# A change to a kernel

A Trainium2 kernel in raw Bass. Each change is traced through the code before it is run; then its result is given, and at the end why.

## The inputs

From the reference program:

~~~python
D_MODEL = 1024
BATCH = 1
SEQ = 256
DEPTH = 1
GRID_W = 64
CTX_LEN = 256
N_MIXERS = 2
MIXER_GDN = 0
MIXER_POOL = 1
N_DIRS = 2
GDN_HEADS = 8
GDN_HEAD_DIM = 128
GDN_KEY_DIM = GDN_HEADS * GDN_HEAD_DIM
GDN_VALUE_DIM = GDN_HEADS * GDN_HEAD_DIM
GDN_QKV_DIM = 2 * GDN_KEY_DIM + GDN_VALUE_DIM
GDN_AB_DIM = N_DIRS * 2 * GDN_HEADS
GDN_PROJ_DIM = GDN_QKV_DIM + GDN_VALUE_DIM + GDN_AB_DIM
CONV_W = 5
CHUNK = 64
POOL_WINDOWS = (2, 4, 8, 16)
POOL_GROUPS = len(POOL_WINDOWS)
POOL_GROUP_DIM = D_MODEL // POOL_GROUPS
N_EXPERTS = 16
EC_CAPACITY_FACTOR = 2
D_EXPERT = 2048
N_MOD = 6
RMS_EPS = 1e-6
DEPTH_2 = 2
Q_BLOCK = 128
D_RNN = 1024
N_RNN_BLOCKS = 8
RNN_BLOCK = D_RNN // N_RNN_BLOCKS
CONV_WIDTH = 4
LRU_C = 8.0
N_HEADS = 16
HEAD_DIM = 64
D_ATTN = N_HEADS * HEAD_DIM
D_FF = 2816
EPS = 1e-6
N_BRANCH = 2
OFF_LRU_X = 0
OFF_LRU_G = OFF_LRU_X + D_RNN
OFF_Q = OFF_LRU_G + D_RNN
OFF_K = OFF_Q + D_ATTN
OFF_V = OFF_K + D_ATTN
OFF_F = OFF_V + D_ATTN
def setup_inputs(seed=0):
    out = dict(first_inputs(seed))
    for name, value in second_inputs(seed + 1).items():
        if name != "x":
            out[name + "_2"] = value
    return out
def setup_inputs(seed=0):
    import zlib
    import numpy as np
    out = dict(_drawn_inputs(seed))
    spreads = {}
    factors = {'ctx': 4.091,
     'c_ctx': 8.0,
     'b_mod': 2.801,
     'norm_mix_g': 8.0,
     'norm_ffn_g': 8.0,
     'gdn_o_gain': 8.0,
     'g_ffn1_2': 4.462,
     'g_mix_2': 4.825,
     'b_gate_2': 8.0,
     'conv_b_2': 2.822,
     'b_a_2': 26.841,
     'b_x_2': 8.0,
     'g_q_2': 8.0,
     'g_k_2': 8.0,
     'g_ffn2_2': 5.088}
    for name, (base, spread) in spreads.items():
        noise = np.random.default_rng([zlib.crc32(name.encode()), seed]).standard_normal(out[name].shape)
        drawn = base * np.exp(spread * noise) if base else spread * noise
        out[name] = __import__('jax').numpy.asarray(drawn.astype(out[name].dtype))
    for name, factor in factors.items():
        out[name] = (out[name] * factor).astype(out[name].dtype)
    return out
~~~

## The kernel

This version passes the check below. Parts that the changes do not touch are left out, as marked.

~~~python
import math
from contextlib import ExitStack
import concourse.bass as bass
from concourse import mybir
ALU = mybir.AluOpType
ACT = mybir.ActivationFunctionType
F32 = mybir.dt.float32
AX_X = mybir.AxisListType.X
P = 128
D = 1024
KC = D // P
T = 256
# ... lines 13 to 15 left out
EXPERTS = 16
# ... lines 17 to 19 left out
NRE = 10
# ... lines 21 to 26 left out
AH = 16
# ... lines 28 to 42 left out
class Signals:
    def __init__(self, nc, ctx, stage, per_turn):
        self.per = per_turn
        self.sem = {n: ctx.enter_context(nc.semaphore(f"{stage}_{n}")) for n in per_turn}
# ... lines 47 to 55 left out
class Turns:
    def __init__(self, nc, ctx, stage, per_turn):
        self.per = per_turn
        self.sem = {n: ctx.enter_context(nc.semaphore(f"{stage}_{n}")) for n in per_turn}
# ... lines 60 to 68 left out
def first_block_mixer(nc, env, ctx, tiles):
    a = env.inputs
    def sb(name, shape):
        return tiles.enter_context(nc.sbuf_tensor(name, shape, F32))
# ... lines 73 to 133 left out
    fs_out = nc.dram_tensor("blocks_out", (4, 2, 64, 1024), F32, kind="Internal").ap()
    s_vec = ctx.enter_context(nc.semaphore("small_loaded"))
    s_x = ctx.enter_context(nc.semaphore("x_loaded"))
    s_ab = ctx.enter_context(nc.semaphore("ab_loaded"))
    s_mod = ctx.enter_context(nc.semaphore("w_mod_late_loaded"))
    s_w = [ctx.enter_context(nc.semaphore(f"w_head_{n}_loaded")) for n in "qkvz"]
    s_wo = [ctx.enter_context(nc.semaphore(f"w_out_{n}_loaded")) for n in range(2)]
    s_fsw = ctx.enter_context(nc.semaphore("blocks_written"))
    s_fsr = ctx.enter_context(nc.semaphore("blocks_read"))
    s_inw = ctx.enter_context(nc.semaphore("inverses_written"))
    s_xl = ctx.enter_context(nc.semaphore("x_blocks_loaded"))
    s_yl = ctx.enter_context(nc.semaphore("y_blocks_loaded"))
    s_h1 = ctx.enter_context(nc.semaphore("y_ps"))
    s_hp = ctx.enter_context(nc.semaphore("y_part_added"))
    rt = Turns(nc, ctx, "router", {"wrp_zero": 1, "c_ps": 1, "c_logits": 1, "mcoef": 1, "wrp": 1})
    early = tiles.enter_context(ExitStack())
# ... lines 150 to 154 left out
    hd = Turns(nc, ctx, "head", {
# ... lines 156 to 159 left out
    pr = Turns(nc, ctx, "pair", {
# ... lines 161 to 165 left out
    env.mix = pr
    env.oT = oT
    env.s_wo = s_wo
    env.s_h1 = s_h1
    env.s_hp = s_hp
    env.mixer_sems = [*rt.sem.values(), *hd.sem.values(), *pr.sem.values(), s_vec, s_x, s_ab, s_mod, *s_w, *s_wo, s_fsw, s_fsr, s_inw, s_xl, s_yl, s_h1, s_hp]
# ... lines 172 to 176 left out
    def blocks_loaded(eng, p, which):
        to, s_in, wide = ((X, s_xl, 2), (Y, s_yl, 4))[which]
        for d in range(2):
            src = fs_out[p, d if which == 0 else 1 - d, 32 * d:32 * d + 32].rearrange("(u b) (i j) -> b i u j", b=4, i=32)
            for b in range(4):
                at = b % wide * 32
                eng.dma_start(to[32 * b:32 * b + 32, 8 * d:8 * d + 8, at:at + 32], src[b]).then_inc(s_in, 16)
    def last_head(p):
        return min(2 * p + 3, HEADS - 1)
    def sync(sp):
        for n in (2, 3, 0, 1):
            src = a["ctx"] if n < 2 else a["x"]
            sp.dma_start(xrow[:, n, :], src[0, (n % 2) * P:(n % 2 + 1) * P, :]).then_inc(s_x, 16)
# ... lines 190 to 193 left out
        for name, n in rows:
            v = a[name]
            v = v if len(v.shape) == 1 else v.rearrange("a b -> (a b)")
# ... lines 197 to 221 left out
        def blocks_in(p):
            sp.wait_ge(hd.sem["A"], hd.at(2 * p + 1, "A"))
            if p == 1:
                for s in pre.sem.values():
                    sp.sem_clear(s)
# ... lines 227 to 272 left out
    def tensor(pe):
# ... lines 274 to 299 left out
        for n in range(EARLY_MOD):
            pe.wait_ge(env.full[n], 16)
            w = ring[:, n, :].rearrange("p (k n q c) -> p k q n c", k=2, n=4, q=4)
            for kk in range(2):
                for q in range(4):
                    i = nc.tensor.matmul(ps[4][32 * q:32 * q + 32, :], cact[:, 2 * n + kk, :], w[:, kk, q], start=(n == 0 and kk == 0), stop=(n == EARLY_MOD - 1 and kk == 1),
# ... lines 306 to 439 left out
        def levels(p):
# ... lines 441 to 443 left out
            for hh in range(2):
                for t in range(4):
                    at = slice((hh * 4 + t) * 32, (hh * 4 + t + 1) * 32)
                    for n, (d, src, dst) in enumerate(((0, 1, 0), (0, 3, 2), (1, 0, 1), (1, 2, 3))):
                        u = unit(d, hh, t)
                        i = nc.tensor.matmul(ps[0][rows32(dst), at], A[rows32(src), par, u, cols32(dst)], Y[rows32(src), u, cols32(src)],
# ... lines 450 to 458 left out
            for hh in range(2):
                for t in range(4):
# ... lines 461 to 465 left out
                    for d, b, dst in ((0, 0, 1), (1, 3, 2)):
                        u = unit(d, hh, t)
                        i = nc.tensor.matmul(ps[1][rows32(dst), at], G32[rows32(b), hh * 4 + t, :], X[rows32(b), u, cols32(b % 2)],
# ... lines 469 to 475 left out
            for hh in range(2):
                for t in range(4):
                    at = slice((hh * 4 + t) * 64, (hh * 4 + t + 1) * 64)
                    for d, src, dst in ((0, hi, lo), (1, lo, hi)):
                        u = unit(d, hh, t)
                        i = nc.tensor.matmul(ps[0][dst, at], A[src, par, u, dst], Y[src, u, src], start=True, stop=True, skip_group_check=True)
# ... lines 482 to 589 left out
    def scalar(act):
# ... lines 591 to 612 left out
        def tap(h, name, dst, bank, j, n):
            got(name + "_ps", h)
            w = 96 + 2 * 24 + j * 8 + h
            nc.scalar.activation(dst, ps[bank][:, 0:n], ACT.Copy, scale=vec[:, w:w + 1]).then_inc(hd.next(name + "tap"), 1)
# ... lines 617 to 979 left out
        pool.wait_ge(env.slab_free, EARLY_MOD)
        for p in range(PAIRS):
            if p:
                pool.wait_ge(s_inw, 32 * p)
            flat = R.rearrange("p i j -> p (i j)")
            nc.gpsimd.memset(flat, 0.0).then_inc(pr.next("r_zero"), 1)
            pool.wait_ge(s_fsr, 32 * (p + 1))
            pool.wait_ge(pr.sem["r_zero"], pr.at(p, "r_zero"))
            nc.gpsimd.tensor_copy(F[32:64], RT[32:64].rearrange("p i j -> p j i")).then_inc(pr.next("f_low"), 1)
            pool.wait_ge(pr.sem["f_low"], pr.at(p, "f_low", 1))
            nc.gpsimd.memset(flat[:, 0:1024:33], 1.0).then_inc(pr.next("fs"), 1)
            for j in range(31):
                m, n = 31 - j, j + 1
                pool.wait_ge(pr.sem["fs"], pr.at(p, "fs", 2 * j + 1))
                t = outer[:, 0:m * n].rearrange("p (m n) -> p m n", m=m)
                nc.gpsimd.tensor_tensor(t, F[:, j + 1:, j:j + 1].to_broadcast((64, m, n)), R[:, j:j + 1, 0:n].to_broadcast((64, m, n)), ALU.mult).then_inc(pr.next("fs"), 1)
                pool.wait_ge(pr.sem["fs"], pr.at(p, "fs", 2 * j + 2))
                i = nc.gpsimd.tensor_tensor(R[:, j + 1:, 0:n], R[:, j + 1:, 0:n], t, ALU.subtract)
                if j < 30:
                    i.then_inc(pr.next("fs"), 1)
                else:
                    i.then_inc(pr.next("f_low"), 1)
            pool.wait_ge(pr.sem["f_low"], pr.at(p, "f_low"))
            nc.gpsimd.tensor_copy(RT, R.rearrange("p i j -> p j i")).then_inc(pr.next("inverses"), 1)
    def close():
        pre.close(1)
        rt.close(1)
        hd.close(HEADS)
        pr.close(PAIRS)
    return (sync, tensor, scalar, vector, gpsimd), close
GATE_UP_DOWN = (("g", 0), ("u", 0), ("g", 1), ("u", 1), ("g", 2), ("u", 2), ("g", 3), ("u", 3),
                ("d", 0), ("d", 1), ("d", 2), ("d", 3))
EXPERT_SLABS = len(GATE_UP_DOWN)
def slabs_through(kind, j):
    return EARLY_MOD + GATE_UP_DOWN.index((kind, j)) + 1
def expert_slab(env, e, i):
    kind, j = GATE_UP_DOWN[i]
    w = env.inputs[{"g": "moe_w_gate", "u": "moe_w_up", "d": "moe_w_down"}[kind]][0]
    return w[bass.ds(e, 1)].rearrange("o (j p r) n -> p (o j) r n", p=P, r=4 if kind == "d" else 2)[:, j]
def moe_prefetch(nc, env, sp, first, end):
    for i in range(first, end):
        env.load(sp, i, expert_slab(env, 0, i))
def first_block_moe(nc, env, ctx, tiles):
    a = env.inputs
    def sb(name, shape):
        return tiles.enter_context(nc.sbuf_tensor(name, shape, F32))
    const, ring, ps, hT, modT, vec = env.const, env.ring, env.ps, env.hT, env.modT, env.vec
    ident = const[:, C_ID, :]
    ones = const[:, C_ONES, :]
    G = 4
    GC = D // G
    utok = sb("u_token_major", [P, NT, D])
    gain = sb("chosen_gain_shift", [P, 2, 4, 2])
    more = sb("slab_ring_more", [P, NRE - NR, SLAB])
    LAG = 4
    beats = sb("beaten_then_hidden", [P, LAG * (T + P)])
    late = beats[:].rearrange("p (e t) -> p e t", e=LAG)[:, :, 0:T]
    early = beats[:].rearrange("p (e t) -> p e t", e=LAG)[:, :, T:T + P]
    junk = beats[:, 0:512]
    ssq = sb("norm_sums", [P, 2, NT])
    rn = sb("norm_scale", [P, 3, NT])
    lgT = sb("logits_grouped", [P, T])
    lg = sb("logits", [P, NT, EXPERTS])
    aff = sb("affinity", [P, NT, EXPERTS])
    mx = sb("aff_stats", [P, 3, NT])
    cnt = sb("rank_counts", [P, 2, NT, EXPERTS])
    pick = sb("one_hot", [P, NT, EXPERTS, CAP])
    pickg = sb("one_hot_of_group", [P, NT, 4 * CAP])
    gsel = sb("one_hot_gated_rep", [P, NT, G, CAP])
    gpT = lgT
    xg = sb("chosen_xT", [P, 2, KC, 4 * CAP])
    sg = beats[:, 0:512]
    hid = beats[:, 0:512]
    hidT = beats[:, 512:1024].rearrange("p (c s) -> p c s", c=4)
    ys = beats[:, 1024:1024 + GC]
    pre = Signals(nc, ctx, "moe_pre", {n: 0 for n in (
        "h1", "late_ps", "utok_ps", "lgT", "lg_ps", "m_sq", "m_root", "m_self", "m_max", "m_exp", "m_aff", "utok_out",
        "rank_rows_ps", "ranks", "beat_ps", "zeroed", "picked", "xs_ps", "xs_out", "xs_out_a", "m_h2", "rows_zero")})
    ex = Signals(nc, ctx, "expert", {"gsel": EXPERTS, "gpT_ps": EXPERTS, "gpT": EXPERTS, "silu_gate_done": EXPERTS, "hidden": EXPERTS, "hidT_ps": EXPERTS, "hidT": EXPERTS,
                                     "y_out": EXPERTS, "comb_ps": EXPERTS, "pickg": EXPERTS // 4 - 1, "xg_ps": EXPERTS // 2 - 2, "xg": EXPERTS // 2 - 2, "lvecs_ps": 1, "lvecs": 1})
    s_rows = ctx.enter_context(nc.semaphore("layer_rows_loaded"))
    env.m_h2 = pre.sem["m_h2"]
    env.lvecs = ex.sem["lvecs"]
    ROW_BANK = (5, 6, 7, 0, 1, 2, 3, 4)
    def freed(q, i):
        return EARLY_MOD + q * EXPERT_SLABS + i
    def slot_of(s):
        return ring[:, s, :] if s < NR else more[:, s - NR, :]
    def first_bank(k):
        return ps[(6, 7, 0, 1)[k // 2]][:, (k % 2) * P:(k % 2 + 1) * P]
    def late_bank(m):
        return ps[4 + m % 4][:, (m // 4) * T:(m // 4 + 1) * T]
    def layer_rows():
        found = []
        for l in range(LAYERS):
            at = 0
            for name in ("g_ffn1_2", "g_mix_2", "b_gate_2", "conv_w_2", "conv_b_2", "b_a_2", "b_x_2", "lam_2", "g_ffn2_2"):
                v = a[name][l]
                v = v.rearrange("w (n p) -> (w n) p", p=P) if len(v.shape) == 2 else v.rearrange("(n p) -> n p", p=P)
                found.append((env.rows[at:at + v.shape[0], l, :], v))
                at += v.shape[0]
            for name in ("g_q_2", "g_k_2"):
                for half in range(2):
                    found.append((env.rows[at:at + 1, l, half * HD:(half + 1) * HD], a[name][l:l + 1, :]))
                at += 1
            found.append((env.rows[at:at + 1, l, 0:AH], a["b_forget_2"][l:l + 1, :]))
            assert at + 1 == NVL
        assert len(found) == 28
        return found
    def sync(sp):
        rows = layer_rows()
        for e in range(EXPERTS):
            for i in range(NR if e == 0 else 0, EXPERT_SLABS):
                n = e * EXPERT_SLABS + i
# ... lines 1094 to 1108 stand in the diff
        def late_token(k):
            pe.wait_ge(pre.sem["h1"], k + 1)
            i = nc.tensor.matmul(ps[0][32 * (k % 4):32 * (k % 4) + 32, 0:T], env.wrp[:, k, :], hT[:, k, :], start=(k < 4), stop=(k >= 4), skip_group_check=True)
            if k == KC - 1:
                i.then_inc(pre.next("late_ps"), 1)
            for t in range(NT):
                i = nc.tensor.transpose(ps[1 + 2 * (k // 4) + t][:, (k % 4) * P:(k % 4 + 1) * P], hT[:, k, t * P:(t + 1) * P], ident)
            if k % 4 == 3:
                i.then_inc(pre.next("utok_ps"), 1)
        for m in range(KC):
            w = ring[:, NR - 1 if m < 4 else 4, :].rearrange("p (k n) -> p k n", k=KC)
            if m >= 4:
                pe.wait_ge(pre.sem["h1"], m - 3)
            for k in (HEADS - 2, HEADS - 1):
                i = nc.tensor.matmul(late_bank(m), w[:, k, (m % 4) * P:(m % 4 + 1) * P], env.oT[:, k, :],
                                     start=(k == HEADS - 2), stop=(k == HEADS - 1), skip_group_check=True)
            i.then_inc(env.s_h1, 1)
            if m >= 2:
                late_token(m - 2)
        late_token(KC - 2)
        late_token(KC - 1)
        pe.wait_ge(pre.sem["lgT"], 1)
        for t in range(NT):
            i = nc.tensor.transpose(ps[0][:, T + t * P:T + (t + 1) * P], lgT[:, t * P:(t + 1) * P], ident)
        i.then_inc(pre.next("lg_ps"), 1)
        for r in range(2):
            for s, src in enumerate((env.mcoef[:], modT[:, 0, 24:32])):
                for h in range(2):
                    i = nc.tensor.matmul(ps[7][64 * h:64 * h + 64, 8 * s + 4 * r:8 * s + 4 * r + 4], const[:, C_ID, r:P:2], src[:, h:KC:2], start=(r == 0 and s == 0), stop=True, skip_group_check=True)
        i.then_inc(pre.next("lg_ps"), 1)
        pe.wait_ge(pre.sem["lgT"], 2)
        pe.wait_ge(pre.sem["m_aff"], 1)
        def rank_rows(e):
            b = ROW_BANK[e // 2]
            if e // 2 >= 4 and e % 2 == 0:
                pe.wait_ge(pre.sem["utok_out"], e // 2 - 3)
            for t in range(NT):
                i = nc.tensor.transpose(ps[b][:, (e % 2) * T + t * P:(e % 2) * T + (t + 1) * P], aff[:, t, e:e + 1].to_broadcast((P, P)), ident)
            if e % 2:
                i.then_inc(pre.next("rank_rows_ps"), 1)
        for e in range(LAG + 2):
            rank_rows(e)
        for e in range(EXPERTS):
            pe.wait_ge(pre.sem["ranks"], 2 * max(e + 1, 2))
            q = e % 4
            one = const[:, C_SLOT, 95 - e // 4:127 - e // 4]
            nc.tensor.matmul(ps[5][32 * q:32 * q + 32, 0:T], one, late[:, e % LAG, :], start=(e < 4), stop=False, skip_group_check=True)
            i = nc.tensor.matmul(ps[5][32 * q:32 * q + 32, 0:P], one, early[:, e % LAG, :], start=False, stop=(e >= EXPERTS - 4), skip_group_check=True)
            i.then_inc(pre.next("beat_ps"), 1)
            if e % 2 and e + LAG + 1 < EXPERTS:
                rank_rows(e + LAG + 1)
                rank_rows(e + LAG + 2)
        pe.wait_ge(pre.sem["lgT"], 3)
        for t in range(NT):
            i = nc.tensor.transpose(ps[5][:, T + t * P:T + (t + 1) * P], lgT[:, t * P:(t + 1) * P], ident)
        i.then_inc(pre.next("lg_ps"), 1)
        def chosen(out, k, onehot):
            for t in range(NT):
                i = nc.tensor.matmul(out, utok[:, t, k // 2 * T + k % 2:(k // 2 + 1) * T:2], onehot[:, t], start=(t == 0), stop=(t == NT - 1), skip_group_check=True)
            return i
        pe.wait_ge(pre.sem["picked"], 2)
        first = pick[:, :, 0:4, :].rearrange("p t e s -> p t (e s)")
        for k in range(KC):
            i = chosen(first_bank(k), k, first)
            if k % 2 == 1:
                i.then_inc(pre.next("xs_ps"), 1)
        pe.wait_ge(pre.sem["zeroed"], 1)
        pe.wait_ge(pre.sem["xs_out"], 2)
        pe.wait_ge(pre.sem["xs_out_a"], 2)
        for m in range(4):
            nc.tensor.matmul(ps[4 + m][:, 0:2], hid[:, 0:P], hid[:, 0:2], start=True, stop=False, skip_group_check=True)
        def column_groups(i, kk, out, x, cols, first, last):
            for c in range(G):
                ins = nc.tensor.matmul(out[32 * c:32 * c + 32, 0:cols], x, slot_of((q * EXPERT_SLABS + i) % NRE).rearrange("p (k n) -> p k n", k=2 if cols == 512 else 4)[:, kk, c * cols:(c + 1) * cols],
                                       start=first, stop=last, skip_group_check=True)
            return ins
        for q in range(EXPERTS):
            x = xg[:, q // 4 % 2, :, q % 4 * CAP:(q % 4 + 1) * CAP]
            if q % 4 in (1, 2) and q + 4 < EXPERTS:
                half = q % 4 - 1
                pe.wait_ge(ex.sem["pickg"], q // 4 + 1)
                for k in range(4 * half, 4 * half + 4):
                    ins = chosen(ps[2][:, (k % 4) * P:(k % 4 + 1) * P], k, pickg)
                ins.then_inc(ex.next("xg_ps"), 1)
            if q == EXPERTS - 1:
                pe.wait_ge(s_rows, 16 * 28)
                for l in range(LAYERS):
                    ins = nc.tensor.transpose(ps[2][:, l * P:l * P + NVL], env.rows[0:NVL, l, :], const[0:NVL, C_ID, 0:NVL])
                ins.then_inc(ex.next("lvecs_ps"), 1)
            for i, (kind, j) in enumerate(GATE_UP_DOWN):
                n = q * EXPERT_SLABS + i
                pe.wait_ge(env.full[n % NRE], 16 * ((n % NRE < EARLY_MOD) + n // NRE + 1))
                if kind == "d":
                    if j == 0:
                        pe.wait_ge(ex.sem["gsel"], q + 1)
                        for t in range(NT):
                            ins = nc.tensor.transpose(ps[3][:, 256 + t * P:256 + (t + 1) * P], gsel[:, t].rearrange("p g s -> p (g s)"), ident)
                        ins.then_inc(ex.next("gpT_ps"), 1)
                        if q == EXPERTS - 1:
                            pe.wait_ge(ex.sem["lvecs"], 1)
                        if q % 4 in (1, 2) and q + 4 < EXPERTS:
                            pe.wait_ge(ex.sem["xg"], q // 4 * 2 + q % 4)
                        pe.wait_ge(ex.sem["hidden"], q + 1)
                        for c in range(4):
                            ins = nc.tensor.transpose(ps[2][:, c * P:(c + 1) * P], hid[:, c:512:4], ident)
# ... lines 1214 to 1219 stand in the diff
                        ins = column_groups(i, kk, ps[0 if kind == "g" else 1], x[:, 2 * j + kk, :], 512, j == 0 and kk == 0, j == 3 and kk == 1)
                ins.then_inc(env.slab_free, 1)
            pe.wait_ge(ex.sem["gpT"], q + 1)
            pe.wait_ge(ex.sem["y_out"], q + 1)
            for half in range(2):
                for g in range(G):
                    ins = nc.tensor.matmul(ps[4 + g][:, half * T:(half + 1) * T], ys[32 * g:32 * g + 32, half * P:(half + 1) * P], gpT[32 * g:32 * g + 32, :],
                                           start=False, stop=False, skip_group_check=True)
            ins.then_inc(ex.next("comb_ps"), 1)
    def scalar(act):
        for half in range(2):
            if half:
                act.wait_ge(pre.sem["late_ps"], 1)
                nc.scalar.activation(lgT[:], ps[0][:, 0:T], ACT.Copy).then_inc(pre.next("lgT"), 1)
            act.wait_ge(pre.sem["utok_ps"], half + 1)
            for t in range(NT):
                if half or t:
                    act.wait_ge(pre.sem["m_sq"], 2 * half + t)
                nc.scalar.activation(junk, ps[1 + 2 * half + t][:, :], ACT.Square, accum_out=ssq[:, half, t:t + 1]).then_inc(pre.next("m_sq"), 1)
        act.wait_ge(pre.sem["lg_ps"], 2)
        i = nc.scalar.activation(gain[:].rearrange("p s j r -> p s r j"), ps[7][:, 0:16].rearrange("p (s r j) -> p s r j", s=2, r=2), ACT.Copy)
        i.then_inc(pre.next("lgT"), 1)
        act.wait_ge(pre.sem["m_self"], 1)
        nc.scalar.activation(rn[:, 1, :], rn[:, 0, :], ACT.Sqrt, scale=1.0 / D, bias=env.eps[:, 0:1]).then_inc(pre.next("m_root"), 1)
        act.wait_ge(pre.sem["m_max"], 1)
        for t in range(NT):
            nc.scalar.activation(aff[:, t, :], lg[:, t, :], ACT.Exp, bias=mx[:, 0, t:t + 1], accum_out=mx[:, 1, t:t + 1]).then_inc(pre.next("m_exp"), 1)
        for n in range(4):
            nc.scalar.activation(utok[:, n % 2, (n // 2) * 512:(n // 2 + 1) * 512], ps[1 + n][:, :], ACT.Copy, scale=rn[:, 2, n % 2:n % 2 + 1]).then_inc(pre.next("utok_out"), 1)
        act.wait_ge(pre.sem["beat_ps"], EXPERTS)
        nc.scalar.activation(lgT[:], ps[5][:, 0:T], ACT.Copy).then_inc(pre.next("lgT"), 1)
        for n in (1, 3):
            act.wait_ge(pre.sem["xs_ps"], n + 1)
            for k in (2 * n, 2 * n + 1):
                i = nc.scalar.activation(xg[:, 0, k, :], first_bank(k), ACT.Identity, scale=gain[:, 0, k // 2, k % 2:k % 2 + 1], bias=gain[:, 1, k // 2, k % 2:k % 2 + 1])
            i.then_inc(pre.next("xs_out_a"), 1)
        for q in range(EXPERTS):
            act.wait_ge(env.slab_free, freed(q, slabs_through("g", 3) - EARLY_MOD))
            nc.scalar.activation(sg, ps[0][:, :], ACT.Silu).then_inc(ex.next("silu_gate_done"), 1)
            act.wait_ge(ex.sem["gpT_ps"], q + 1)
            nc.scalar.activation(gpT[:], ps[3][:, 256:512], ACT.Copy).then_inc(ex.next("gpT"), 1)
            act.wait_ge(ex.sem["hidT_ps"], q + 1)
            nc.scalar.activation(hidT.rearrange("p c s -> p (c s)"), ps[2][:, :], ACT.Copy).then_inc(ex.next("hidT"), 1)
    def vector(dve):
        def link(ins):
            ins.then_inc(pre.next("m_self"), 1)
            dve.wait_ge(pre.sem["m_self"], pre.made["m_self"])
        dve.wait_ge(env.s_hp, KC)
        for m in range(KC):
            dve.wait_ge(env.s_h1, KC + m + 1)
            nc.vector.scalar_tensor_tensor(hT[:, m, :], late_bank(m), modT[:, 0, 16 + m:17 + m], hT[:, m, :], ALU.mult, ALU.add).then_inc(pre.next("h1"), 1)
        dve.wait_ge(pre.sem["lg_ps"], 1)
        dve.wait_ge(pre.sem["m_sq"], 4)
        link(nc.vector.tensor_tensor(rn[:, 0, :], ssq[:, 0, :], ssq[:, 1, :], ALU.add))
        link(nc.vector.reduce_sum(lg[:], ps[0][:, T:2 * T].rearrange("p (t q e) -> p t e q", t=NT, q=4)[:, :, 0:EXPERTS, :], AX_X))
        dve.wait_ge(pre.sem["m_root"], 1)
        link(nc.vector.reciprocal(rn[:, 2, :], rn[:, 1, :]))
        for t in range(NT):
            i = nc.vector.scalar_tensor_tensor(lg[:, t, :], lg[:, t, :], rn[:, 2, t:t + 1], env.cvec[:], ALU.mult, ALU.add)
        link(i)
        link(nc.vector.reduce_max(mx[:, 2, :], lg[:], AX_X))
        nc.vector.tensor_scalar(mx[:, 0, :], mx[:, 2, :], -1.0, None, ALU.mult).then_inc(pre.next("m_max"), 1)
        dve.wait_ge(pre.sem["m_exp"], 2)
        link(nc.vector.reciprocal(mx[:, 1, :], mx[:, 1, :]))
        for t in range(NT):
            i = nc.vector.tensor_scalar(aff[:, t, :], aff[:, t, :], mx[:, 1, t:t + 1], None, ALU.mult)
        i.then_inc(pre.next("m_aff"), 1)
        dve.wait_ge(pre.sem["m_aff"], 1)
        for e in range(EXPERTS):
            if e % 2 == 0:
                dve.wait_ge(pre.sem["rank_rows_ps"], e // 2 + 1)
            if e >= LAG:
                dve.wait_ge(pre.sem["beat_ps"], e - LAG + 1)
            row = ps[ROW_BANK[e // 2]][:, (e % 2) * T:(e % 2 + 1) * T]
            nc.vector.scalar_tensor_tensor(late[:, e % LAG, :], row, aff[:, 1, e:e + 1], const[:, C_TIE:C_TIE + 2, :].rearrange("p a b -> p (a b)"),
                                           ALU.is_ge, ALU.mult, accum_out=cnt[:, 0, 1, e:e + 1]).then_inc(pre.next("ranks"), 1)
            nc.vector.scalar_tensor_tensor(early[:, e % LAG, :], row[:, 0:P], aff[:, 0, e:e + 1], const[:, C_TIE + 1, :],
                                           ALU.is_ge, ALU.mult, accum_out=cnt[:, 0, 0, e:e + 1]).then_inc(pre.next("ranks"), 1)
# ... lines 1298 to 1344 left out
        env.weighted = weighted
# ... lines 1346 to 1367 left out
    w += [("w_in_2", "cols", n * 512, 512) for n in range(2)]
    w += [("w_in_2", "cols", D, 512)]
    w += [("w_a_2", "blocks", 0, 8), ("w_x_2", "blocks", 0, 8)]
    w += [("w_in_2", "cols", D + 512, 512)]
    w += [("w_in_2", "cols", 5 * D + AH + n * 512, 512) for n in range(4)]
    w += [(name, "cols", n * 512, 512) for name in ("w_lru_out_2", "w_attn_out_2", "w_o_2") for n in range(2)]
    plan = up1 + down1 + w + up2 + down2
    assert len(plan) % NRD == 0
    return plan
LAYER_PLAN = layer_plan()
LAYER_SLABS = len(LAYER_PLAN)
SLABS_BEFORE = EARLY_MOD + EXPERTS * EXPERT_SLABS
V_FFN, V_MIX, V_BG, V_CW, V_CB, V_BA, V_BX, V_LAM, V_GQ, V_GK, V_BF, NVL = (0, 96), 8, 16, 32, 64, 72, 80, 88, 104, 105, 106, 107
def layer_slab(env, layer, i):
    name, how, at, n = LAYER_PLAN[i]
    w = env.inputs[name][bass.ds(layer, 1)]
    if how == "blocks":
        return w.rearrange("o n c d -> c (o n) d")
    w = w.rearrange("o (k p) n -> p (o k) n", p=P)
    return w[:, at:at + n, :] if how == "rows" else w[:, :, at:at + n]
FIRST_SLOT = EXPERTS * EXPERT_SLABS % NRE
def layer_slot(i):
    return FIRST_SLOT + i % NRD
def layer_prefetch(nc, env, sp):
    for i in range(NRD):
        sp.wait_ge(env.slab_free, EARLY_MOD + EXPERTS * EXPERT_SLABS - NRE + i + 1)
        env.load(sp, layer_slot(i), layer_slab(env, 0, i))
def second_block(nc, env, out, ctx):
    def sb(name, shape):
        return ctx.enter_context(nc.sbuf_tensor(name, shape, F32))
    const, ring, ps, hT, vec = env.const, env.ring, env.ps, env.hT, env.vec
    ident = const[:, C_ID, :]
    ones = const[:, C_ONES, :]
    vall = env.vall
    lam = sb("lru_softplus", [P, 5, KC])
    uT = sb("layer_uT", [P, KC, T])
    hid = sb("ffn_hidden", [P, FC, T])
    gates = hid[:, 0:16, :]
    Sx = hid[:, 16:22, :].rearrange("p a b -> p (a b)").rearrange("p (b h c) -> p b h c", b=2, h=2)
    qn = sb("qnT", [P, KC, T])
    kn = sb("knT", [P, KC, T])
    vtok = sb("v_tokens", [P, NT, D])
    xr = sb("lru_x", [P, KC, T])
    r = sb("lru_r", [P, KC, T])
    ig = sb("lru_i", [P, KC, T])
    la = xr
    gl = sb("lru_gelu", [P, KC, T])
    ug = gl
    sqn = r
    sqb = r[:].rearrange("p (b n) t -> p b (n t)", n=2)
    oT = qn
    rnb = sb("rnorms", [P, 512])
    rnx = sb("first_rnorm", [P, T])
    pT = (sb("probsT", [P, 384])[:], env.router[:])
    fg = sb("forget", [64 + AH, 3, T])
    cumt = sb("cum_tokens", [P, NT, AH])
    mx = sb("attn_stats", [P, 2, 3, NT, 2])
    xrow = r[:].rearrange("p k t -> p (k t)")
    s_out = env.s_out
    pre = Signals(nc, ctx, "out", {"first_sum_ps": 0, "first_root": 0, "first_self": 0, "first_x": 0, "outT_ps": 0, "out_rows": 0, "out_rows_a": 0})
    ly = Signals(nc, ctx, "layer", {
        "l_self": 86, "lam_x": 1, "ug": 24, "gate_sc": 4, "down_ps": 12, "q_sc": 2, "nsq": 12, "nsum_ps": 3, "nred": 6, "nroot": 3, "xn": 24,
        "up_ps": 212, "gate_act": 40, "hid": 44, "xsums": 72, "wsums": 188, "up_copy": 107, "joined": 116, "res": 12,
        "qk_ps": 4, "qk_sq": 8, "qk_sum_ps": 8, "qk_root": 8, "qk_norm": 8, "v_out": 2,
        "f_in": 1, "f_act": 3, "cum": 1, "cumT_ps": 1, "cumt": 1,
        "xr0": 4, "xr": 4, "ra_ps": 3, "r": 4, "ix_ps": 3, "i": 4, "lgelu": 4, "gate": 8,
        "lam": 1, "ix": 4, "lru_act": 4, "lru": 4,
        "s_ps": 8, "s_masked": 8, "s_max": 8, "s_exp": 8, "p_norm": 8, "pT_ps": 16, "pT": 16, "o_ps": 8, "o_out": 8,
        "yl_ps": 1, "ml": 2, "m": 8})
    spare = [ring[:, slot, :] for slot in (0, 5, 1)]
    assert set((0, 5, 1)).isdisjoint(range(FIRST_SLOT, FIRST_SLOT + NRD))
    wsum = [[spare[par][:, 1024 * i:1024 * (i + 1)].rearrange("p (k n) -> p k n", k=4) for i in range(4)] for par in range(2)]
    wsum_down = [[spare[par][:, 1024 * i:1024 * (i + 1)].rearrange("p (k n) -> p k n", k=2) for i in range(4)] for par in range(2)]
    xsum = [spare[2][:, 512 * i:512 * (i + 1)].rearrange("p (k n) -> p k n", k=4) for i in range(4)]
    hsum = [[spare[2][:, 2048 + 1024 * par + 256 * i:2048 + 1024 * par + 256 * (i + 1)].rearrange("p (k n) -> p k n", k=2) for i in range(4)] for par in range(2)]
    down_kept = [xr[:, 2 * i:2 * i + 2, :].rearrange("p a (b t) -> p (a b) t", b=2) for i in range(4)]
    DOWN_AT = [sum(DOWN[:d]) for d in range(len(DOWN))]
# ... lines 1445 to 1450 stand in the diff
    J_11, J_22, J_12 = range(1, 4)
    C_P1, C_U2, C_P5 = range(1, 4)
    def quarter(s, i, t):
        c = 4 * s + 2 * i
        return c < FC, hid[:, c % FC:c % FC + 2, t * P:(t + 1) * P]
    def up_at(n, s, event):
        return 151 * n + 1 + 6 * (s - 1) + event
    def joined_at(n, s, event):
        return 86 * n + 3 * (s - 1) + event
    def copied_at(n, s, event):
        return 76 * n + 3 * (s - 1) + event
    def wsum_at(n, s, event):
        return 124 * n + 4 * (s - 1) + event
    def xsum_at(n, event):
        return 44 * n + event
    def hsum_at(n, d, event):
        return 44 * n + 4 + 4 * d + event
    def quarter_of_h(i, t):
        return hT[:, 4 * i:4 * i + 4, t * P:(t + 1) * P]
    def last_hidden(n, d):
        return hid_at(n, 5 + ((DOWN_AT[d] + DOWN[d] - 1) // 2 + 1) // 2)
    def gate_at(n, s):
        return 20 * n + min(2 + 4 * s, 20)
    def hid_at(n, s):
        return 22 * n + (2 if s == 5 else 2 + 4 * (s - 5))
    TAIL = 5
    TAIL_BANKS = ((2, 3, 4), (5, 6, 7), (0, 1, 2), (3, 4, 5), (6, 7, 2))
    TAIL_CHUNK = (4, 0, 4, 0, 4)
    W_P1, W_P5, W_P6, W_P2, W_P7, W_P3 = range(1, 7)
    K_P1, K_P5, K_U2 = range(1, 4)
    J_21 = 4
    tail_x = (gl, oT, oT, xr, xr)
    tail_xsum = [([kn[:].rearrange("p k (h t) -> p (k h) t", h=2)[:, 4 * i:4 * i + 4, :] for i in range(4)], [r[:].rearrange("p k (h t) -> p (k h) t", h=2)[:, 4 * i:4 * i + 4, :] for i in range(4)], xsum)[set_] for set_ in (0, 1, 1, 2, 2)]
    tail_set = (0, 1, 1, 2, 2)
    tail_kept = [[spare[2][:, 2048 + 1024 * par + 256 * i:2048 + 1024 * par + 256 * (i + 1)].rearrange("p (j t) -> p j t", j=2) for i in range(3)] for par in range(2)]
    V_BANKS = ((0, 1, 7), (2, 3, 7))
    def v_up_at(s, event):
        return 61 + 6 * s + event
    def v_joined_at(s, event):
        return 30 + 3 * s + event
    def v_copied_at(s, event):
        return 31 + 3 * s + event
    def v_wsum_at(s, event):
        return 64 + 4 * s + event
    def v_xsum_at(event):
        return 28 + event
    def v_quarter(s, i, t):
        return vtok[:, t, 512 * s + 256 * i:512 * s + 256 * (i + 1)]
    MIX_BANKS = ((0, 1, 2), (3, 1, 2))
    MIX_SLAB = (24, 25, 26, 29, 30, 31, 32, 33)
    def mix_up_at(u, event):
        return 73 + 6 * u + event
    def mix_joined_at(u, event):
        return 36 + 4 * u + event
    def mix_copied_at(u, event):
        return 37 + 3 * u + event
    def mix_wsum_at(u, event):
        return 72 + 4 * u + event
    def mix_quarter(u, i, t):
        tile, first = ((r, 0), (gl, 2), (gates, 4))[u // 2 if u < 4 else 2]
        c = 4 * (u - first) + 2 * i
        return tile[:, c:c + 2, t * P:(t + 1) * P]
    def tail_up_at(v, event):
        return 121 + 6 * v + event
    def tail_joined_at(v, event):
        return 68 + 4 * v - (v == 4) + event
    def tail_copied_at(v, event):
        return 61 + 3 * v + event
    def tail_wsum_at(v, event):
        return 104 + 4 * v + event
    def tail_xsum_at(set_, event):
        return 32 + 4 * set_ + event
    def full_at(layer, i):
        s = layer_slot(i)
        return layer * (16 * LAYER_SLABS // NRD) + 16 * (len(range(s, EXPERTS * EXPERT_SLABS, NRE)) + (s < EARLY_MOD) + i // NRD + 1)
    def sync(sp):
        base = SLABS_BEFORE - NRD + 1
# ... lines 1528 to 1536 left out
    def tensor(pe):
        for l in range(LAYERS):
            slab = [0]
            def take():
                i = slab[0]
                pe.wait_ge(env.full[layer_slot(i)], full_at(l, i))
# ... lines 1543 to 1546 left out
            def first_slab(n, name):
# ... lines 1548 to 1550 left out
                for k in range(KC):
                    if k == (4 if l == 0 and n == 0 else 3):
# ... lines 1553 to 1556 left out
                        for kk in range(terms):
                            weight = env.gain0[:, 0, kk:kk + 1].to_broadcast((P, P)) if l == 0 and n == 0 else ones
                            i = nc.tensor.matmul(ps[(3 if l else 7, 3, 7)[n]][:, 0:T], weight, sqn[:, kk, :], start=(kk == 0), stop=(kk == terms - 1))
                        i.then_inc(ly.next("nsum_ps"), 1)
                        if l == 0 and n == 0:
                            for kk in range(KC):
                                i = nc.tensor.matmul(ps[6][:, 0:T], ones, sqn[:, kk, :], start=(kk == 0), stop=(kk == KC - 1))
# ... lines 1564 to 1900 left out
    def bank_of_run(l, name, b, first_slab, before=0):
# ... lines 1902 to 1908 left out
    def scalar(act):
        act.wait_ge(env.lvecs, 1)
        for l in range(LAYERS):
# ... lines 1912 to 1926 left out
            def norm(n):
                for c in range(4):
                    act.wait_ge(ly.sem["res"], ly.value(l, "res", 4 * (n - 1) + c + 1))
                    if n == 2:
                        dst, src = sqn[:, 2 * c:2 * c + 2, :], hT[:, 2 * c:2 * c + 2, :]
                    else:
                        i, t = QUARTERS[c]
                        dst, src = sqn[:, 4 * i:4 * i + 4, t * P:(t + 1) * P], quarter_of_h(i, t)
                    nc.scalar.activation(dst, src, ACT.Square).then_inc(ly.next("nsq"), 1)
                act.wait_ge(ly.sem["nsum_ps"], ly.value(l, "nsum_ps", n + 1))
                nc.scalar.activation(rnb[:, 0:T], ps[(3, 3, 7)[n]][:, 0:T], ACT.Sqrt, bias=env.eps[:, 0:1], scale=1.0 / D).then_inc(ly.next("nroot"), 1)
            def ffn(n):
# ... lines 1939 to 1941 left out
                for s in range(1, UP):
                    X, Y = (two(ps[3 * (s % 2) + i][:, 0:T]) for i in range(2))
                    def copied(event, dst, src):
                        act.wait_ge(ly.sem["up_ps"], ly.value(l, "up_ps", up_at(n, s, event)))
                        nc.scalar.activation(dst, src, ACT.Copy).then_inc(ly.next("up_copy"), 1)
                    def gate_joined(i, t, event):
                        gate, dst = quarter(s, i, t)
                        if gate:
                            act.wait_ge(ly.sem["joined"], ly.value(l, "joined", joined_at(n, s, event)))
                            nc.scalar.activation(dst, dst, ACT.Silu).then_inc(ly.next("gate_act"), 1)
# ... lines 1952 to 1958 left out
                    gate, dst = quarter(s, 1, 0)
                    if gate:
                        act.wait_ge(env.slab_free, through(l, S_UP[n] + s))
                        nc.scalar.activation(dst, X, ACT.Silu).then_inc(ly.next("gate_act"), 1)
# ... lines 1963 to 1988 left out
            def v_copied(s, which):
                dst = tail_kept[s % 2][which]
                made, bank = ((W_P1, 0), (W_P6, 0), (W_P5, 1))[which]
                act.wait_ge(ly.sem["up_ps"], ly.value(l, "up_ps", v_up_at(s, made)))
                nc.scalar.activation(dst.rearrange("p j t -> p (j t)"), ps[V_BANKS[s][bank]][:, 0:T], ACT.Copy).then_inc(ly.next("up_copy"), 1)
# ... lines 1994 to 2002 left out
            for n, (f, s, b) in enumerate(((ACT.Abs, 1.0, 0.0), (ACT.Exp, -1.0, 0.0), (ACT.Ln, 1.0, 1.0))):
                src = fg[0:AH, 0, :] if n == 0 else fg[0:AH, 1, :]
                nc.scalar.activation(fg[0:AH, 1, :], src, f, scale=s, bias=b).then_inc(ly.next("f_act"), 1)
# ... lines 2006 to 2033 left out
            def rx_out(which):
                dst, bias, name, dn, s = ((r, V_BA, "ra_ps", "r", S_WA), (ig, V_BX, "ix_ps", "i", S_WX))[which]
                for b in range(4):
                    act.wait_ge(ly.sem[name], ly.value(l, name, b + 1)) if b < 3 else act.wait_ge(env.slab_free, through(l, s))
                    for j in range(2):
                        n = 2 * b + j
                        i = nc.scalar.activation(dst[:, n, :], ps[(2 + b) % 4][:, j * T:(j + 1) * T], ACT.Sigmoid, bias=vl[:, bias + n:bias + n + 1])
# ... lines 2041 to 2096 left out
            for v in range(TAIL):
                p1, u2, p5 = tail_kept[v % 2]
                X, Y = (two(ps[b][:, 0:T]) for b in TAIL_BANKS[v][0:2])
                for made, dst, src in ((W_P1, p1, X), (W_P5, p5, Y), (W_P6, u2, X)):
                    act.wait_ge(ly.sem["up_ps"], ly.value(l, "up_ps", tail_up_at(v, made)))
                    nc.scalar.activation(dst, src, ACT.Copy).then_inc(ly.next("up_copy"), 1)
# ... lines 2103 to 2107 left out
    def vector(dve):
        for l in range(LAYERS):
# ... lines 2110 to 2170 left out
            def wsums(n, s, first):
# ... lines 2172 to 2181 left out
                if first:
                    dve.wait_ge(env.full[layer_slot(i)], full_at(l, i))
# ... lines 2184 to 2192 left out
            def ffn(n):
# ... lines 2194 to 2196 left out
                for s in range(1, UP):
                    X, Y, Z = (two(ps[3 * (s % 2) + i][:, 0:T]) for i in range(3))
                    p1, u2, p5 = kept[s % 2]
                    def joined(i, t, event, produced, copied, src, own):
                        gate, dst = quarter(s, i, t)
                        dve.wait_ge(ly.sem["up_ps"], ly.value(l, "up_ps", up_at(n, s, produced)))
                        dve.wait_ge(ly.sem["up_copy"], ly.value(l, "up_copy", copied_at(n, s, copied)))
                        nc.vector.tensor_tensor(dst if gate else own, src, own, ALU.add).then_inc(ly.next("joined"), 1)
                        if not gate:
                            dve.wait_ge(ly.sem["gate_act"], ly.value(l, "gate_act", 20 * n + (1 if s == 5 else 20)))
                            dve.wait_ge(ly.sem["joined"], ly.value(l, "joined", joined_at(n, s, event)))
                            nc.vector.tensor_tensor(dst, own, dst, ALU.mult).then_inc(ly.next("hid"), 1)
# ... lines 2209 to 2215 left out
                    gate, dst = quarter(s, 1, 0)
                    if not gate:
                        dve.wait_ge(env.slab_free, through(l, S_UP[n] + s))
                        nc.vector.tensor_tensor(dst, X, dst, ALU.mult).then_inc(ly.next("hid"), 1)
# ... lines 2220 to 2232 left out
                def half_added(i, t, src):
                    return nc.vector.scalar_tensor_tensor(quarter_of_h(i, t), src, 0.5, quarter_of_h(i, t), ALU.mult, ALU.add)
# ... lines 2235 to 2291 left out
            def v_wsums(s, first):
# ... lines 2293 to 2296 left out
                if first:
                    dve.wait_ge(env.full[layer_slot(i)], full_at(l, i))
# ... lines 2299 to 2312 left out
            for b in range(8):
                dve.wait_ge(ly.sem["qk_root"], ly.value(l, "qk_root", b + 1))
                link(nc.vector.reciprocal(rnb[:], rnb[:]))
                dst, g = (qn, V_GQ) if b < 4 else (kn, V_GK)
                raw = qn[:, 2 * b:2 * b + 2, :] if b < 2 else two(ps[b % 4][:, :])
                nc.vector.scalar_tensor_tensor(dst[:, 2 * (b % 4):2 * (b % 4) + 2, :], raw, vl[:, g:g + 1], two(rnb[:]), ALU.mult, ALU.mult).then_inc(ly.next("qk_norm"), 1)
# ... lines 2319 to 2333 left out
            def mix_wsums(u, first):
# ... lines 2335 to 2338 left out
                if first:
                    dve.wait_ge(env.full[layer_slot(i)], full_at(l, i))
# ... lines 2341 to 2348 left out
            def mix_joined(u, i, t, made, copied, bank, own):
                src = two(ps[MIX_BANKS[u % 2][bank]][:, 0:T])
                if own is None:
                    dve.wait_ge(env.slab_free, through(l, MIX_SLAB[u]))
                    ins = nc.vector.tensor_copy(mix_quarter(u, i, t), src)
                else:
                    dve.wait_ge(ly.sem["up_ps"], ly.value(l, "up_ps", mix_up_at(u, made)))
                    dve.wait_ge(ly.sem["up_copy"], ly.value(l, "up_copy", mix_copied_at(u, copied)))
                    ins = nc.vector.tensor_tensor(mix_quarter(u, i, t), src, tail_kept[u % 2][own], ALU.add)
# ... lines 2358 to 2442 left out
            def tail_wsums(v, first):
# ... lines 2444 to 2447 left out
                if first:
                    dve.wait_ge(env.full[layer_slot(i)], full_at(l, i))
# ... lines 2450 to 2460 left out
            def tail_joined(v, i, t, event, made, copied, src, own):
                c = TAIL_CHUNK[v] + 2 * i
                cols = slice(t * P, (t + 1) * P)
                if own is not None:
                    dve.wait_ge(ly.sem["up_ps"], ly.value(l, "up_ps", tail_up_at(v, made)))
                    dve.wait_ge(ly.sem["up_copy"], ly.value(l, "up_copy", tail_copied_at(v, copied)))
                    nc.vector.tensor_tensor(own, src, own, ALU.add).then_inc(ly.next("joined"), 1)
                    dve.wait_ge(ly.sem["joined"], ly.value(l, "joined", tail_joined_at(v, event)))
                else:
                    dve.wait_ge(env.slab_free, through(l, S_LO + 1 + v))
                    own = src
# ... lines 2472 to 2541 left out
def build(nc, inputs, out):
    env = Env()
    env.inputs = inputs
    with ExitStack() as ctx:
        env.ctx = ctx
        def sb(name, shape):
            return ctx.enter_context(nc.sbuf_tensor(name, shape, F32))
        env.const = sb("const_masks", [P, N_SHARED, P])
        env.ring = sb("slab_ring", [P, NR, SLAB])
        env.hT = sb("hT", [P, KC, T])
        env.modT = sb("modT", [P, 2, 48])
        env.vec = sb("vec_cols", [P, 216])
        env.eps = sb("eps_col", [P, 2])
        env.router = sb("router_then_probs", [P, 384])
        env.wr = env.router[:, 0:KC * EXPERTS].rearrange("p (k e) -> p k e", k=KC)
        env.wrp = env.router[:, KC * EXPERTS:].rearrange("p (k e) -> p k e", k=KC)
        env.mcoef = sb("moe_coef", [P, KC])
        env.cvec = sb("shift_logits", [P, EXPERTS])
        env.rows = sb("layer_vec_rows", [P, LAYERS, P])
        env.vall = sb("layer_vecs_all", [P, LAYERS, NVL])
        env.gain0 = sb("first_gains", [P, 2, KC])
        env.ps = [ctx.enter_context(nc.psum_tensor(f"bank{i}", [P, 512], F32)) for i in range(8)]
        env.full = [ctx.enter_context(nc.semaphore(f"slot_full{i}")) for i in range(NRE)]
        env.s_out = ctx.enter_context(nc.semaphore("out_stored"))
        env.slab_free = env.ctx.enter_context(nc.semaphore("slab_free"))
        def load(eng, slot, src):
            k, n = src.shape[1], src.shape[2]
            eng.dma_start(env.ring[:, slot, 0:k * n].rearrange("p (k n) -> p k n", k=k), src).then_inc(env.full[slot], 16)
        env.load = load
        env.moe_prefetch = lambda sp, first, end: moe_prefetch(nc, env, sp, first, end)
        env.layer_prefetch = lambda sp: layer_prefetch(nc, env, sp)
        with ExitStack() as mixer_ctx, ExitStack() as tiles:
            mixer, mixer_close = first_block_mixer(nc, env, mixer_ctx, tiles)
            tiles.close()
            moe, moe_close = first_block_moe(nc, env, ctx, tiles)
        dense, dense_close = second_block(nc, env, out, ctx)
# ... lines 2578 to 2629 left out
_INS = ["x", "c", "ctx", "c_ctx", "w_mod", "b_mod", "norm_mix_g", "norm_ffn_g", "gdn_w_in", "gdn_conv_w", "gdn_a_log",
# ... lines 2631 to 2634 left out
def kernel(**inputs):
# ... lines 2636 to 2641 left out
    for name in _INS:
        arrays[f"in_{name}"] = _np.ascontiguousarray(inputs[name])
        aps[name] = nc.dram_tensor(f"in_{name}", arrays[f"in_{name}"].shape, _mybir.dt.float32, kind="ExternalInput").ap()
    arrays["in_masks"] = constants()
    aps["const"] = nc.dram_tensor("in_masks", arrays["in_masks"].shape, _mybir.dt.float32, kind="ExternalInput").ap()
# ... lines 2647 to 2650 left out
~~~

## The check

Each version is built for the chip and then run in the instruction-level simulator with its race detector on. The run must end, and the outputs must be finite and agree with the reference within bounds. A version can fail by a data race, a semaphore race, a deadlock, NaN or inf, wrong values, a read of memory that it has not written, or a refusal by the build. The simulator fills memory that was never written with NaN and refuses most reads of bytes that still belong to an earlier tile. The race detector takes semaphore waits and drains, with what follows from them, as order. Queue order serves between TensorE's matmuls and transposes, except in the row-tile case below; on another engine it does not order a compute instruction's write after an earlier compute instruction's read, whatever the distance. It also counts as data races, when nothing orders them, two engines on one PSUM bank and 32-partition quadrant, reads included; two matmuls from different row tiles of one tiling mode into one bank and quadrant; and two Pool instructions in which different Q7 cores both read or both write the same 16 partitions, the cores being counted from each operand's start partition. A wait on an engine's compute instruction covers its earlier compute instructions. Most reads of SBUF or PSUM bytes last written under another tensor's name are refused, padding included.

## Change 1, to the kernel above

~~~diff
--- before.py
+++ after.py
@@ -1094,15 +1094,21 @@
                 if n >= NRE:
                     sp.wait_ge(env.slab_free, freed(0, n - NRE + 1))
                 src = expert_slab(env, e, i)
-                sp.dma_start(slot_of(n % NRE).rearrange("p (k n) -> p k n", k=src.shape[1]), src).then_inc(env.full[n % NRE], 16)
+                dst = slot_of(n % NRE).rearrange("p (k n) -> p k n", k=src.shape[1])
+                if n == EXPERTS * EXPERT_SLABS - 1:
+                    for s in env.mixer_sems:
+                        sp.sem_clear(s)
+                    sp.dma_start(dst[:, 0:1], src[:, 0:1]).then_inc(env.full[n % NRE], 16)
+                    for r in (1, 2, 3):
+                        sp.dma_start(dst[:, r:r + 1], src[:, r:r + 1]).then_inc(env.last_slab[r - 1], 16)
+                else:
+                    sp.dma_start(dst, src).then_inc(env.full[n % NRE], 16)
                 if e == 1 and i == 0:
                     sp.wait_ge(pre.sem["rows_zero"], 1)
                 if 1 <= e <= 3 and rows:
                     to, src = rows.pop(0)
                     sp.dma_start(to, src).then_inc(s_rows, 16)
         assert not rows
-        for s in env.mixer_sems:
-            sp.sem_clear(s)
         env.layer_prefetch(sp)
     def tensor(pe):
         pe.wait_ge(env.mix.sem["oT"], env.mix.at(HEADS // 2 - 1, "oT"))
@@ -1214,6 +1220,8 @@
                         ins.then_inc(ex.next("hidT_ps"), 1)
                         pe.wait_ge(ex.sem["hidT"], q + 1)
                     for kk in range(4):
+                        if n == EXPERTS * EXPERT_SLABS - 1 and kk:
+                            pe.wait_ge(env.last_slab[kk - 1], 16)
                         ins = column_groups(i, kk, ps[3], hidT[:, kk, 32 * j:32 * j + 32], GC, j == 0 and kk == 0, j == 3 and kk == 3)
                 else:
                     for kk in range(2):
@@ -1445,6 +1453,7 @@
     BANK = {1: 0, 6: 1, 2: 3, 5: 4, 3: 5, 4: 6, 7: 7}
     LAST_ORDER = (1, 6, 7, 2, 5, 3, 4)
     QUARTERS = ((0, 0), (1, 1), (0, 1), (1, 0))
+    env.last_slab = [ctx.enter_context(nc.semaphore(f"last_slab_piece{r}")) for r in (1, 2, 3)]
     kept = [[gl[:, 4 * par + i, :].rearrange("p (j t) -> p j t", j=2) for i in range(3)] for par in range(2)]
     UP = 2 * FF // 512
     E_P1, E_P2, E_P6, E_P5, E_P7, E_P3 = range(1, 7)
~~~

### Trace

1. The diff, hunk by hunk.
 - Moe `sync`: for `n == 191` (16 experts * 12 slabs, minus 1) the loop over `env.mixer_sems` now runs before the slab's load. The load becomes four DMAs of `dst[:, r:r+1]`. Piece 0 increments `env.full[1]`, and pieces 1, 2 and 3 increment `env.last_slab[0..2]`. The clear after the loop is removed.
 - Moe `tensor`: at `n == 191`, kk = 1, 2, 3 wait on `env.last_slab[kk-1]` at 16.
 - `second_block`: three semaphores are allocated on `ctx`.

2. Shapes. The last entry of `GATE_UP_DOWN` is `("d", 3)`, so `expert_slab` uses r = 4. `w` rearranged as `p (o j) r n` and indexed `[:, j]` gives [128, 4, 1024]. `src.shape[1]` is 4, and `dst` is slot 191 % 10 = 1 viewed with k = 4. Slot 1 lies in `ring`, since `spare` also takes `ring[:, slot, :]` for slot 1. Each piece is [128, 1, 1024] on both sides, with partitions in dim 0 and 4 KiB contiguous runs. That is a plain fp32 copy issued from SP, legal on HWDGE, with far fewer than 65,535 descriptors per engine. The four pieces are disjoint and cover r = 0..3, the whole 4096-column slab.

3. Reader mapping. `column_groups` with cols = 256 views the slot with k = 4 and reads `[:, kk, c*256:(c+1)*256]`, so kk reads exactly piece r = kk. At kk = 0 the wait is `env.full[1]` at `16 * ((1 < EARLY_MOD) + 19 + 1)`. Uses of slot 1 are n = 1, 11, ..., 191, which is 20 loads at +16 each, and piece 0 supplies the twentieth. At kk = 1 the wait is `last_slab[0]` (r = 1), at kk = 2 `last_slab[1]` (r = 2), at kk = 3 `last_slab[2]` (r = 3). Every piece has its own semaphore and a wait for the full 16. The Trainium skill's DMA page says an intermediate value does not tell which bytes have landed and that, when two DMAs in flight share one semaphore, a wait for the first one's count can pass before it has fully landed. Neither problem arises: piece 0 on `full[1]` has no other load in flight beside it, because load 181 was waited by TensorE before slab 181 was freed.

4. Does any piece overwrite a slab in use? Before n = 191 SP waits `slab_free >= freed(0, 182)`, that is EARLY_MOD + 182. Slab 181, the last tenant of slot 1, is the 182nd expert slab freed, so its TensorE reads are done. The wait precedes all four DMAs. Closed by `sp.wait_ge(env.slab_free, freed(0, n - NRE + 1))`.

5. Does a later user of slot 1 meet an unfinished piece? Layer slots start at FIRST_SLOT = 192 % 10 = 2, and the assertion keeps 0, 5 and 1 out of them. Slot 1 becomes `spare[2]`, with `xsum` in its first 2048 columns, that is rows r = 0 and 1, and other scratch above. Its writers' first waits are partly left out. Any writer ordered after the kk = 3 matmuls (the final `slab_free` increment, `comb_ps` or later) is also after TensorE's waits for pieces 1 to 3, since a wait on a matmul's increment covers TensorE's earlier matmuls, which stand behind those waits. The old version needed that same order after the slab's last reads at every kk, as all kk read the slot. The new DMAs are therefore covered by the order that the reads require.

6. Does `env.last_slab` exist when the moe functions are traced? `first_block_moe` returns its `sync` and `tensor` bodies without running them. `dense, dense_close = second_block(...)` follows immediately, and it assigns the list on the shared `env`. No trace of a `sync` or `tensor` body stands between the two calls. Both bodies look the name up when called, as they already do for other names. The driver after line 2578 is left out, but it comes after the assignment.

7. Are the three semaphores zero at first use? `mixer_ctx` is closed before `second_block`, so their numbers may be ones the mixer held, with old values. The candidates are the members of `env.mixer_sems`, which are cleared just before piece 0 is issued, and the mixer's `pre`, which SP clears at p == 1. Both clears precede the new DMAs in SP program order. Had the clear stayed after the loop, it could have wiped these increments; the hunk moves it ahead of them.

8. Can TensorE's wait on `last_slab[0]` be met by a stale count before the clear? TensorE first waits `full[1]` for the twentieth load. That DMA is issued by SP after the clears, so its completion carries the clear into TensorE's order. Only then does it reach kk = 1. Old increments lie before the clear, and the only increment after it is one DMA's 16. If piece 1 lands before piece 0, its count simply stays at 16. This closes with `pe.wait_ge(env.full[n % NRE], ...)` standing ahead of the kk loop.

9. Is the earlier clear ordered after the mixer semaphores' last waits? The moe still waits on three of them: TensorE on `oT`, DVE on `s_hp` (KC) and on `s_h1` up to 2*KC. DVE's `h1` increments follow the latter, and TensorE waits on them in `late_token`, long before any expert slab is freed. SP's `slab_free` wait at EARLY_MOD + 182 covers that. In the old code the clear came after the same wait, with only the DMA issue between; an issued DMA gives SP no completion order. No `rows` wait or load falls there either, since those need e <= 3. The set of things ordered before the clear is unchanged.

10. Is anything that relied on the clear being late harmed? Second-block users of reused numbers need the clear before their first increment, and it now comes earlier. Users reached through the full load of slab 191 even gain an order they lacked, since the old DMA was issued before the clear. The new allocations come after `pre` and `ly`, so those take the same numbers as before.

11. Semaphore count. `ly` has 54, the dense `pre` 7, the moe 22 + 14 + 1, and the env 12, giving 110; three more make 113, with the mixer's released by then.

12. Could it deadlock? SP issues all four pieces with no wait among them, and then `layer_prefetch` waits for `slab_free` at EARLY_MOD + 183, reached when slab 182 is freed. TensorE's three waits depend only on DMAs already issued. All three DMA increments reach 16. In `ps[3]` the accumulation keeps its `first`/`last` flags and its matmul order; the waits only fall between matmuls.

13. Weighing. No access is left without an order, and each wait has exactly one source after the clear. The riskiest new access is TensorE's kk = 1 read behind a possibly recycled semaphore. It is closed by the moved `sp.sem_clear(s)` together with the `full[1]` wait that precedes the kk loop. The remaining doubt is in left-out lines: the first users of slot 1 as scratch and the driver. The forecast is a pass.

Verdict before the run: it passes the check (chance of passing: 88 in 100).

### Result

The version passed the check. It also gave the right result on a Trainium2 chip.

## Why change 1 passed

A near version failed with a semaphore race:

~~~text
SemaphoreRace: Activation (I-13794) increments semaphore 233:layer_nred from 0 to 1 but is not ordered after SP (I-771), which cleared it: on hardware the increment may land before that and be discarded.
~~~

From that version to this one:

~~~diff
--- before.py
+++ after.py
@@ -1058,5 +1058,4 @@
     ex = Signals(nc, ctx, "expert", {"gsel": EXPERTS, "gpT_ps": EXPERTS, "gpT": EXPERTS, "silu_gate_done": EXPERTS, "hidden": EXPERTS, "hidT_ps": EXPERTS, "hidT": EXPERTS,
                                      "y_out": EXPERTS, "comb_ps": EXPERTS, "pickg": EXPERTS // 4 - 1, "xg_ps": EXPERTS // 2 - 2, "xg": EXPERTS // 2 - 2, "lvecs_ps": 1, "lvecs": 1})
-    s_last = [None] + [ctx.enter_context(nc.semaphore(f"last_slab_piece{r}")) for r in (1, 2, 3)]
     s_rows = ctx.enter_context(nc.semaphore("layer_rows_loaded"))
     env.m_h2 = pre.sem["m_h2"]
@@ -1098,7 +1097,9 @@
                 dst = slot_of(n % NRE).rearrange("p (k n) -> p k n", k=src.shape[1])
                 if n == EXPERTS * EXPERT_SLABS - 1:
+                    for s in env.mixer_sems:
+                        sp.sem_clear(s)
                     sp.dma_start(dst[:, 0:1], src[:, 0:1]).then_inc(env.full[n % NRE], 16)
                     for r in (1, 2, 3):
-                        sp.dma_start(dst[:, r:r + 1], src[:, r:r + 1]).then_inc(s_last[r], 16)
+                        sp.dma_start(dst[:, r:r + 1], src[:, r:r + 1]).then_inc(env.last_slab[r - 1], 16)
                 else:
                     sp.dma_start(dst, src).then_inc(env.full[n % NRE], 16)
@@ -1109,6 +1110,4 @@
                     sp.dma_start(to, src).then_inc(s_rows, 16)
         assert not rows
-        for s in env.mixer_sems:
-            sp.sem_clear(s)
         env.layer_prefetch(sp)
     def tensor(pe):
@@ -1223,5 +1222,5 @@
                     for kk in range(4):
                         if n == EXPERTS * EXPERT_SLABS - 1 and kk:
-                            pe.wait_ge(s_last[kk], 16)
+                            pe.wait_ge(env.last_slab[kk - 1], 16)
                         ins = column_groups(i, kk, ps[3], hidT[:, kk, 32 * j:32 * j + 32], GC, j == 0 and kk == 0, j == 3 and kk == 3)
                 else:
@@ -1455,4 +1454,5 @@
     LAST_ORDER = (1, 6, 7, 2, 5, 3, 4)
     QUARTERS = ((0, 0), (1, 1), (0, 1), (1, 0))
+    env.last_slab = [ctx.enter_context(nc.semaphore(f"last_slab_piece{r}")) for r in (1, 2, 3)]
     kept = [[gl[:, 4 * par + i, :].rearrange("p (j t) -> p j t", j=2) for i in range(3)] for par in range(2)]
     UP = 2 * FF // 512
~~~

The easiest break was the reuse of semaphore numbers. The mixer's semaphores are released before `second_block` allocates, so a layer semaphore can carry a number that `sp.sem_clear(s)` still has to clear. Its first increment must come after that clear.

The passing version clears before it issues `dst[:, 0:1]` on `env.full[n % NRE]`. TensorE's `pe.wait_ge(env.full[n % NRE], ...)` for slab 191 therefore carries the clear. So does anything that waits on TensorE's later work: the final `slab_free` increment, `comb_ps` and what follows.

The near version cleared after all four pieces, so no slab 191 load carried the clear. Its message names the result: Activation's first increment of `layer_nred`, number 233, "is not ordered after SP (I-771), which cleared it".

The original kernel also cleared after the loop and passed. The near version took three numbers in `first_block_moe`, while the mixer still held those of `env.mixer_sems`, which likely shifted the layer's names so that `layer_nred` met a cleared number. The allocator is not printed. Allocating in `second_block` after `pre` and `ly` leaves those names unshifted. It also lets `last_slab` take released numbers, and the moved clear is what zeroes those before use. Which of the two edits alone would suffice is not run.

The deciding rule, that a later owner's increment must be ordered after the clear of the same semaphore, comes from the message.

The trace in hindsight. Step 10 decided it: it says users reached through slab 191's full load "gain an order they lacked, since the old DMA was issued before the clear", which is what the near version shows missing. Steps 7 and 8 close the same hazard for `last_slab` itself.

Recounted: slot 191 % 10 = 1 with 20 expert loads, the waits at EARLY_MOD + 182 and + 183, and 54 + 7 + 22 + 14 + 1 + 12 = 110 semaphores, then 113.

Step 5 rests on left-out first writers of slot 1, and step 10's unchanged numbers rest on an unprinted allocator. The pass settles the first doubt for the simulator and is consistent with the second. Step 13 ranks the kk = 1 read above the layer semaphores, which were the place that broke nearby.

To carry over. When a change adds semaphores or moves a `sem_clear` in a kernel that reuses released semaphore numbers, check for each later owner that its first increment is ordered after the clear, for example through a DMA issued after it. Check also whether the new allocation shifts which names get cleared numbers.
